# A change to a kernel

A Trainium2 kernel in raw Bass. Each change is traced through the code before it is run; then its result is given, and at the end why.

## The inputs

From the reference program:

~~~python
D_MODEL = 1024
BATCH = 1
SEQ = 1024
DEPTH = 2
HEAD_DIM = 64
N_MIX_HEADS = D_MODEL // HEAD_DIM
HEADS_A = (3 * N_MIX_HEADS) // 8
HEADS_B = (3 * N_MIX_HEADS) // 8
HEADS_C = N_MIX_HEADS - HEADS_A - HEADS_B
Q_LORA = D_MODEL // 4
KV_LORA = D_MODEL // 8
QK_NOPE = HEAD_DIM
QK_ROPE = HEAD_DIM // 2
V_DIM_A = HEAD_DIM
DILATED_PAIRS = ((128, 1), (512, 4), (2048, 16))
GRID_W = 64
NA_ROWS = 8
NA_COLS = 16
NA_QCOLS = 16
NA_KCOLS = 2 * NA_COLS
D_FF = 4 * D_MODEL
ROPE_THETA = 10000.0
Q_BLOCK = 128
NORM_EPS = 1e-6
NEG_INF = -1e30
COLS_A = Q_LORA + KV_LORA + QK_ROPE
COLS_B = 3 * HEADS_B * HEAD_DIM
COLS_C = 3 * HEADS_C * HEAD_DIM
IN_COLS = COLS_A + COLS_B + COLS_C
WIDTH_A = HEADS_A * V_DIM_A
WIDTH_B = HEADS_B * HEAD_DIM
WIDTH_C = HEADS_C * HEAD_DIM
MIX_WIDTH = WIDTH_A + WIDTH_B + WIDTH_C
kernel_name = "hybrid_mla_dilated_natten_encoder"
_drawn_inputs = setup_inputs
def setup_inputs(seed: int = 0) -> dict:
    key = jax.random.key(seed)
    ks = jax.random.split(key, 16)
    def normal(k, shape, scale):
        return jax.random.normal(k, shape, dtype=jnp.float32) * scale
    def gain(k, shape):
        return 1.0 + 0.02 * jax.random.normal(k, shape, dtype=jnp.float32)
    return {
        "x": normal(ks[0], (BATCH, SEQ, D_MODEL), 1.0),
        "g_mix": gain(ks[1], (DEPTH, D_MODEL)),
        "w_in": normal(ks[2], (DEPTH, D_MODEL, IN_COLS), D_MODEL ** -0.5),
        "q_norm": gain(ks[3], (DEPTH, Q_LORA)),
        "w_uq": normal(ks[4], (DEPTH, Q_LORA, HEADS_A * (QK_NOPE + QK_ROPE)), Q_LORA ** -0.5),
        "kv_norm": gain(ks[5], (DEPTH, KV_LORA)),
        "w_ukv": normal(ks[6], (DEPTH, KV_LORA, HEADS_A * (QK_NOPE + V_DIM_A)), KV_LORA ** -0.5),
        "rpb": normal(ks[7], (DEPTH, HEADS_C, 2 * NA_ROWS - 1, 2 * NA_COLS - 1), 0.1),
        "out_norm_a": gain(ks[8], (DEPTH, WIDTH_A)),
        "out_norm_b": gain(ks[9], (DEPTH, WIDTH_B)),
        "out_norm_c": gain(ks[10], (DEPTH, WIDTH_C)),
        "w_out": normal(ks[11], (DEPTH, MIX_WIDTH, D_MODEL), MIX_WIDTH ** -0.5),
        "g_mlp": gain(ks[12], (DEPTH, D_MODEL)),
        "w_mlp_in": normal(ks[13], (DEPTH, D_MODEL, D_FF), D_MODEL ** -0.5),
        "w_mlp_out": normal(ks[14], (DEPTH, D_FF, D_MODEL), D_FF ** -0.5),
        "g_final": gain(ks[15], (D_MODEL,)),
    }
def setup_inputs(seed=0):
    import zlib
    import numpy as np
    out = dict(_drawn_inputs(seed))
    spreads = {}
    factors = {'q_norm': 6.867,
     'kv_norm': 3.184,
     'out_norm_a': 5.173,
     'out_norm_b': 5.138,
     'out_norm_c': 5.828,
     'g_mlp': 3.05,
     'g_final': 2.871}
    for name, (base, spread) in spreads.items():
        noise = np.random.default_rng([zlib.crc32(name.encode()), seed]).standard_normal(out[name].shape)
        drawn = base * np.exp(spread * noise) if base else spread * noise
        out[name] = jnp.asarray(drawn.astype(out[name].dtype))
    for name, factor in factors.items():
        out[name] = (out[name] * factor).astype(out[name].dtype)
    return out
~~~

## The kernel

This version passes the check below. Parts that the changes do not touch are left out, as marked.

~~~python
import concourse.bass as bass
from concourse import mybir
from contextlib import ExitStack
P = 128
DEPTH = 2
SEQ = 1024
DM = 1024
DFF = 4096
HD = 64
HA, HB, HC = 6, 6, 4
NH = HA + HB + HC
QL, KVL, RA = 256, 128, 32
GRID_W = 64
# ... lines 14 to 18 left out
HI, LO = 0, 1
CA = QL + KVL + RA
# ... lines 21 to 26 left out
UQ = UQ_N + UQ_R
# ... lines 28 to 48 left out
CKR, CKC = 12, 32
CW = CKR * CKC
def c_cols(cb):
    return min(max(16 * cb - 8, 0), GRID_W - CKC)
def key_row0(half):
    return 4 * half
HEADS = [("A", h) for h in range(HA)] + [("B", HA + h) for h in range(HB)] + [("C", HA + HB + h) for h in range(HC)]
ITEMS = [(kind, h, i) for kind, h in HEADS for i in range(8)]
NI = len(ITEMS)
NB = NI // 4
GROUPS = []
ITEM_GROUPS = []
# ... lines 61 to 65 left out
NGR = len(GROUPS)
def schedule():
# ... lines 68 to 81 left out
    turned = ("bq", ST - 3)
    for s in range(ST + 3):
# ... lines 84 to 91 left out
        before, turned = turned, fill.get(s)
# ... lines 93 to 108 left out
    for s in range(ST):
        ev.append(("acc", "cqk", s))
        if s:
            ev.append(("turn", "cqk", s - 1))
        if s == 1:
            ev += split("cv")
    for s in range(ST):
        ev.append(("acc", "cv", s))
        if s == 1:
            ev.append(("turn", "cqk", ST - 1))
    return ev
EVENTS = schedule()
# ... lines 121 to 127 stand in the diff
STAGED = [e for e in ACCS if e[1] in ("bq", "bk", "uq", "ur", "uk", "cqk")]
VSTAGED = [e for e in ACCS if e[1] in ("uv", "bv", "cv")]
NSTG = 4
NTB = 4
NTS = 3
TURN = {"bq": ([P] * 3, F_BQ), "bk": ([P] * 3, F_BK), "uq": ([P] * 3, F_AQ), "uk": ([P] * 3, F_AK),
        "ur": ([P, 96], F_AR), "cqk": ([P] * 4, F_CQ), "lat": ([P] * 3, None)}
STORED = [e for e in TURNS if e[1] != "lat"]
def frees_before(n, act):
    return sum((e[1] in ACT_FREES) == act for e in ACCS[:n])
ACT_FREE_N, DVE_FREE_N = frees_before(len(ACCS), True), frees_before(len(ACCS), False)
def encoder(nc, x_in, wstream, gains, lat_gains, cos_in, sin_in, bias_b, bias_c, ident_in, pair_in, out):
# ... lines 140 to 146 stand in the diff
    top = (nc.sbuf_base + 31) // 32 * 32
    for name, size in [("R0", 32 * KB), ("H", 64 * KB), ("WS", 64 * KB), ("RAW", 16 * KB), ("HN", 8 * KB),
                       ("LAT", 13312), ("ROPE", 2 * KB), ("ID", 512 + 256), ("GB", 4 * KB), ("GL", 1536),
                       ("STAT", 2304 + 64)]:
        at[name] = top
        top += size
    def sb(name, shape, dt, region, offset=0):
        return nc.alloc_sbuf_tensor_at(name, shape, dt, offset=at[region] + offset)
    x = sb("x", [P, ST, DM], f32, "R0")
    hT = sb("hT", [P, 2, KT, SEQ], f32r, "H")
    ws = [sb(f"ws{k}", [P, 2, 4096], f32r, "WS", k * 32 * KB) for k in range(2)]
    w_up = [sb(f"w_up{k}", [P, 2, KT, FG], f32r, "WS", 32 * k * KB) for k in range(2)]
    w_dn = [sb(f"w_dn{k}", [P, 2, FT, DM], f32r, "WS", 32 * k * KB) for k in range(2)]
    hid = [sb(f"hid{k}", [P, 2, FT, SEQ], f32r, "WS", (16 + 32 * k) * KB) for k in range(2)]
# ... lines 161 to 166 left out
    pair = sb("pair", [P, HD], f32, "ID", 512)
    gB = sb("gB", [P, DM], f32, "GB")
    gL = sb("gL", [P, QL + KVL], f32, "GL")
    st_ss = sb("st_ss", [P, 4], f32, "STAT")
    st_sd = sb("st_sd", [P, 4], f32, "STAT", 32)
    st_rs = sb("st_rs", [P, 4], f32, "STAT", 64)
    sl_ss = sb("sl_ss", [P, 2, 2], f32, "STAT", 96)
    sl_sd = sb("sl_sd", [P, 2, 2], f32, "STAT", 128)
    sl_rs = sb("sl_rs", [P, 2, 2], f32, "STAT", 160)
    eps = sb("eps", [P, 1], f32, "STAT", 192)
    a_nm = sb("a_nm", [P, NI], f32, "STAT", 256 + 512)
    a_den = sb("a_den", [P, NI], f32, "STAT", 256 + 1024)
# ... lines 179 to 185 stand in the diff
    kR = sb("kR", [P, SEQ], f32r, "WS", 52 * KB)
    prob = sb("prob", [P, 2, 1024], f32, "WS", 20 * KB)
# ... lines 188 to 194 stand in the diff
    with ctx:
        ps = ctx.enter_context(nc.psum_tensor("ps", [P, 8, 512], f32))
        def sem(name):
            return ctx.enter_context(nc.semaphore(name))
        const_in = sem("const_in")
        eps_set = sem("eps_set")
        ident_loaded = sem("ident_loaded")
        x_loaded = [sem(f"x_loaded{t}") for t in range(ST)]
        gain_in = sem("gain_in")
        gl_in = sem("gl_in")
        gain_free = sem("gain_free")
        raw_in = [sem(f"raw_in{k}") for k in range(2)]
        split_hi = sem("split_hi")
        split_lo = sem("split_lo")
        ss_ready, sd_ready, hn_ready = sem("ss_ready"), sem("sd_ready"), sem("hn_ready")
        nt_done, nt_hi, nt_free = sem("nt_done"), sem("nt_hi"), sem("nt_free")
        acc_done = sem("acc_done")
# ... lines 212 to 218 stand in the diff
        tab_in, kr_in = sem("tab_in"), sem("kr_in")
        head_in = [sem(f"head_in{k}") for k in range(2)]
        value_in = [sem(f"value_in{k}") for k in range(2)]
# ... lines 222 to 228 stand in the diff
        fin_ready = sem("fin_ready")
        fin_out = [sem(f"fin_out{k}") for k in range(2)]
        TN = 3 * 2 * ST
        N_HN = 3 * ST
        passed = sem("passed")
        def hold(eng):
# ... lines 235 to 237 left out
        def unit_of(job, half):
            return 2 * JOBS.index(job) + half
# ... lines 240 to 242 left out
        def up_views(kind, w):
            s = ws[SLOT["up"]]
            uq = s[:, w, 0:2 * UQ].rearrange("p (k n) -> p k n", n=UQ)
# ... lines 246 to 251 left out
        def words(ap):
            return ap.bitcast(f32)
# ... lines 254 to 259 left out
        def _(sp):
# ... lines 261 to 295 left out
            def load_features(l, n):
# ... lines 297 to 300 left out
                hb = words(head[k][:, :])
                kh = h if kind == "A" else h - HA if kind == "B" else h - HA - HB
                fq = {"A": F_AQ, "B": F_BQ, "C": F_CQ}[kind] + kh * HD
                fk = {"A": F_AK, "B": F_BK, "C": F_CK}[kind] + kh * HD
                for part in range(2):
                    rows = slice(64 * part, 64 * part + 64)
                    sp.dma_start(hb[rows, 0:1024], feats[part, fq:fq + HD, :]).then_inc(head_in[k], 16)
                    for w in range(2):
                        sp.dma_start(hb[rows, 1024 * (1 + w):1024 * (2 + w)], feats[w, fk:fk + HD, :])\
                          .then_inc(head_in[k], 16)
                if kind == "A":
                    for q, w in enumerate((HI, HI, LO, LO)):
                        sp.dma_start(hb[32 * q:32 * q + 32, 3072:4096],
                                     feats[w, F_AR + kh * RA:F_AR + (kh + 1) * RA, :]).then_inc(head_in[k], 16)
# ... lines 315 to 334 stand in the diff
                    sp.wait_ge(tst_out[k], (l + 1) * 16 * TST_N[k])
                    hold(sp)
                for k in range(2):
                    sp.wait_ge(vst_out[k], (l + 1) * 16 * (len(VSTAGED) // 2))
                    hold(sp)
            def first_head(l, s, turn, vt):
                if s == 0:
                    sp.wait_ge(acc_done, l * len(ACCS) + job_end("cqk"))
# ... lines 343 to 346 left out
                    for k in range(2):
                        sp.wait_ge(vst_out[k], (l * (len(VSTAGED) // 2) + (vt - k + 1) // 2) * 16)
# ... lines 349 to 355 left out
            with sp.Fori(0, DEPTH) as l:
# ... lines 357 to 366 left out
                for e in EVENTS:
# ... lines 368 to 372 left out
                    elif e in STORED:
# ... lines 374 to 376 left out
                        cols = slice(e[2] * P, (e[2] + 1) * P)
                        widths, f0 = TURN[e[1]]
                        if e[1] == "ur":
                            for j, wd in enumerate(widths):
                                sp.dma_start(feats[:, f0 + j * P:f0 + j * P + wd, cols].rearrange("w p s -> p w s"),
                                             words(tst[0:wd, k, :, j, :])).then_inc(tst_out[k], 16)
                        elif e[1] == "cqk":
                            r = 2 * P // GRID_W * 8
                            for w in range(2):
# ... lines 386 to 391 left out
                                sp.dma_start(
                                    feats[w, F_CK:F_CK + 2 * P, cols].rearrange("(j p) s -> p j s", p=P),
                                    words(tst[:, k, w, 2:4, :])).then_inc(tst_out[k], 16)
                        else:
                            nj = len(widths)
                            for w in range(2):
                                sp.dma_start(
                                    feats[w, f0:f0 + nj * P, cols].rearrange("(j p) s -> p j s", p=P),
                                    words(tst[:, k, w, 0:nj, :])).then_inc(tst_out[k], 16)
# ... lines 401 to 403 left out
                sp.wait_ge(acc_done, l * len(ACCS) + job_end("cv"))
# ... lines 405 to 428 left out
                    sp.dma_start(out[t * P:(t + 1) * P, :], hn[:, t % 2, :]).then_inc(fin_out[t % 2], 16)
            for k in range(2):
                sp.wait_ge(fin_out[k], 16 * (ST // 2) * (DEPTH + 1))
        @block.gpsimd
        def _(pool):
            pool.memset(eps[:, :], EPS).then_inc(eps_set, 1)
# ... lines 435 to 445 stand in the diff
            def use_table(func):
                act.activation(st_sd[:, 3:4], eps[:, 0:1], func)
            use_table(ACT.Sqrt)
            def split_unit(l, u, dst):
                act.wait_ge(raw_in[u % 2], (l * (NU // 2) + u // 2 + 1) * 16)
                act.activation(dst, raw[:, u % 2, 0:dst.shape[-1]], ACT.Copy).then_inc(split_hi, 1)
            def split_job(l, job, half):
                j = JOBS.index(job)
                if 2 <= j < 7:
                    act.wait_ge(acc_done, l * len(ACCS) + job_end(JOBS[j - 2]))
                off = half * unit_len(job, 0)
                split_unit(l, unit_of(job, half), ws[SLOT[job]][:, HI, off:off + unit_len(job, half)])
            def norm_stats(l, base, t, src, groups):
# ... lines 459 to 463 left out
                act.drain()
                act.activation(st_sd[:, 0:len(groups)], st_ss[:, 0:len(groups)], ACT.Sqrt, bias=eps[:, 0:1])\
                   .then_inc(sd_ready, 1)
            def norm_hi(l, base, t):
                for hf in range(2):
                    n = 2 * (base + t) + hf
                    act.wait_ge(nt_done, l * TN + n + 1)
                    act.activation(hT[:, HI, 4 * hf:4 * hf + 4, t * P:(t + 1) * P],
                                   ps[:, 6 + hf, :].rearrange("p (k s) -> p k s", s=P), ACT.Copy).then_inc(nt_hi, 1)
# ... lines 473 to 491 left out
            with act.Fori(0, DEPTH) as l:
# ... lines 493 to 496 left out
                for e in EVENTS:
# ... lines 498 to 501 left out
                    elif e[0] == "acc":
                        kind, s = e[1], e[2]
                        bank = ps[:, acc % 4, :]
                        wd = width_of(kind)
                        if kind == "a":
                            act.wait_ge(acc_done, l * len(ACCS) + acc + 1)
                            act.activation(lat[:, s, :], bank[:, 0:CA], ACT.Copy)
                            act.drain()
# ... lines 510 to 515 left out
                            act.drain().then_inc(acc_free_act, 1)
                            act.activation(sl_sd[:, s % 2, :], sl_ss[:, s % 2, :], ACT.Sqrt, bias=eps[:, 0:1])\
                               .then_inc(lat_sd, 1)
                        elif kind in ("uq", "uk", "cqk"):
                            act.wait_ge(acc_done, l * len(ACCS) + acc + 1)
                            if stg >= NSTG:
                                act.wait_ge(turn_done, l * len(TURNS) + turn_of(stg - NSTG) + 1)
                            dst = stage[:, stg % NSTG, :]
                            if kind == "cqk":
                                act.activation(dst[:, 0:wd // 2], bank[:, 0:wd // 2], ACT.Copy, scale=-HD ** -0.5)
                                act.activation(dst[:, wd // 2:wd], bank[:, wd // 2:wd], ACT.Copy)
                            else:
                                act.activation(dst[:, 0:wd], bank[:, 0:wd], ACT.Copy,
                                               scale=(HD + RA) ** -0.5 if kind == "uq" else 1.0)
                            act.drain().then_inc(acc_free_act, 1)
                        elif e in VSTAGED:
                            act.wait_ge(acc_done, l * len(ACCS) + acc + 1)
                            if vt >= 2:
                                act.wait_ge(vst_out[vt % 2], (l * (len(VSTAGED) // 2) + vt // 2) * 16)
# ... lines 535 to 543 stand in the diff
                        acc += 1
                    else:
                        bank = ps[:, 4 + turn % NTB, :]
                        nj = len(TURN[e[1]][0])
                        act.wait_ge(turn_done, l * len(TURNS) + turn + 1)
                        if turn == 0:
                            act.wait_ge(parked, (l + 1) * 16 * ST)
                        if e[1] == "lat":
                            if e[2] >= 2:
                                act.wait_ge(acc_done, l * len(ACCS) + ACCS.index(("acc", "uv", e[2] - 2)) + 1)
                            act.activation(latT[:, e[2] % 2, HI, :, :],
                                           bank[:, 0:3 * P].rearrange("p (k s) -> p k s", s=P), ACT.Copy)\
                               .then_inc(turn_hi, 1)
                        else:
# ... lines 558 to 560 left out
                            if e[1] == "ur":
                                act.activation(tst[:, k, HI, 0, :], bank[:, 0:P], ACT.Copy)
                                act.activation(tst[0:96, k, HI, 1, :], bank[0:96, P:2 * P], ACT.Copy)
                                act.drain().then_inc(turn_hi, 1)
                            elif e[1] == "cqk":
                                for j in range(2):
                                    act.activation(by_block(tst[:, k, HI, j, :]), from_grid(bank, j), ACT.Copy)
                                act.activation(tst[:, k, HI, 2:4, :],
                                               bank[:, 2 * P:4 * P].rearrange("p (k s) -> p k s", s=P), ACT.Copy)
                                act.drain().then_inc(turn_hi, 1)
                            else:
                                act.activation(tst[:, k, HI, 0:nj, :],
                                               bank[:, 0:nj * P].rearrange("p (k s) -> p k s", s=P), ACT.Copy)\
                                   .then_inc(turn_hi, 1)
                            st_turn += 1
                        turn += 1
                for i in range(NI + 8):
                    if 2 <= i < NI + 2:
                        it = i - 2
                        b = it // 4
# ... lines 581 to 591 stand in the diff
                        act.wait_ge(mx_ready, l * NI + i + 1)
                        if i >= 2:
                            act.wait_ge(t_done, l * NGR + ITEM_GROUPS[i - 2][-1] + 1)
                        s_in = ps[:, 2 * (i % 2):2 * (i % 2) + 2, :].rearrange("p a b -> p (a b)")[:, 0:wd]
                        act.activation(prob[:, i % 2, 0:wd], s_in, ACT.Exp, bias=a_nm[:, i:i + 1],
                                       scale=1.0 if kind == "A" else -1.0,
                                       accum_out=a_den[:, i:i + 1]).then_inc(p_ready, 1)
                    if i == NI:
                        use_table(ACT.Sqrt)
                    n4, part = divmod(i + 2 - 8 * (HA + HB), 4)
                    if 0 <= n4 < 2 * HC:
                        if part == 0:
                            act.wait_ge(biasc_in[n4 % 2], (l * HC + n4 // 2 + 1) * 16)
                        bias = biasC[n4 % 2][:, part, :]
                        act.activation(bias, bias, ACT.Copy, scale=-1.0).then_inc(biasc_neg, 1)
                    if i >= 9 and (i - 9) % 4 == 0 and (i - 9) // 4 < NB:
                        b = (i - 9) // 4
                        act.wait_ge(pv_done, l * NB + b + 1)
# ... lines 610 to 615 left out
                        else:
                            act.wait_ge(mg_done, l * NMG + merges_before(b - b % 2))
                            for c in range(2):
                                cb = 2 * (b % 2) + c
                                src = ps[:, 6 + b % 2, c * 256:(c + 1) * 256].rearrange("p (r c) -> p r c", c=16)
                                dst = oT[:, :].rearrange("p (r c) -> p r c", c=GRID_W)[:, :, 16 * cb:16 * cb + 16]
                                act.activation(dst, src, ACT.Copy)
                            act.drain().then_inc(ot_ready, 1)
# ... lines 624 to 639 left out
                def relus(tile0, first=False):
                    for k in range(4):
# ... lines 642 to 646 left out
                        act.activation(rbuf[:, k % 2, :], ps[:, k % 2, :], ACT.Relu).then_inc(relu_done, 1)
                first = frees_before(len(ACCS) - ST, False)
                def second_norm(t):
                    if t == 1:
                        act.wait_ge(acc_done, l * len(ACCS) + job_end("o0"))
                        raw_wait((0, 0))
                        hi_up(0, 0)
                    act.wait_ge(acc_free_dve, l * DVE_FREE_N + first + t + 1)
# ... lines 655 to 678 left out
        def _(dve):
# ... lines 680 to 683 left out
            def rest(out_lo, full, hi):
                return dve.tensor_tensor(out_lo, full, words(hi), ALU.subtract)
            def split_job(l, job, half):
# ... lines 687 to 692 left out
                rest(s[:, LO, off:off + n], raw[:, u % 2, 0:n], s[:, HI, off:off + n]).then_inc(split_lo, 1)
            def norm_scale(l, base, t, src, groups):
                dve.wait_ge(sd_ready, l * N_HN + base + t + 1)
                dve.reciprocal(st_rs[:, 0:len(groups)], st_sd[:, 0:len(groups)])
                dve.drain()
# ... lines 698 to 700 left out
                dve.drain().then_inc(hn_ready, 1)
                if t == ST - 1:
                    dve.drain().then_inc(gain_free, 1)
            def norm_lo(l, base, t):
                for hf in range(2):
                    dve.wait_ge(nt_hi, l * TN + 2 * (base + t) + hf + 1)
                    cols = slice(t * P, (t + 1) * P)
                    rest(hT[:, LO, 4 * hf:4 * hf + 4, cols], ps[:, 6 + hf, :].rearrange("p (k s) -> p k s", s=P),
                         hT[:, HI, 4 * hf:4 * hf + 4, cols]).then_inc(nt_free, 1)
# ... lines 710 to 717 left out
            def rope(dst, src, s, nh, half, scale):
# ... lines 719 to 727 left out
                dve.drain()
                dve.tensor_tensor(o[:, :, 0, :], a[:, :, 0, :], b[:, :, 1, :], ALU.subtract)
                return dve.tensor_tensor(o[:, :, 1, :], b[:, :, 0, :], a[:, :, 1, :], ALU.add)
            def split_a(l, half):
                n = unit_len("a", half)
                off = half * unit_len("a", 0)
                dve.wait_ge(split_hi, l * NU + NU + half + 1)
                s = ws[SLOT["a"]]
                rest(s[:, LO, off:off + n], raw[:, half, 0:n], s[:, HI, off:off + n]).then_inc(split_lo, 1)
# ... lines 737 to 741 left out
            with dve.Fori(0, DEPTH) as l:
# ... lines 743 to 746 left out
                for e in EVENTS:
                    if e[0] == "split":
                        split_job(l, e[1], e[2])
                    elif e[0] == "acc":
                        kind, s = e[1], e[2]
                        bank = ps[:, acc % 4, :]
                        wd = width_of(kind)
                        if kind == "a":
# ... lines 755 to 760 left out
                            dve.drain()
# ... lines 762 to 766 left out
                            dve.drain().then_inc(lat_ready, 1)
                        elif kind in ("bq", "bk", "ur"):
                            dve.wait_ge(acc_done, l * len(ACCS) + acc + 1)
                            if stg == 0:
                                dve.wait_ge(parked, (l + 1) * 16 * ST)
                            if stg >= NSTG:
                                dve.wait_ge(turn_done, l * len(TURNS) + turn_of(stg - NSTG) + 1)
                            dst = stage[:, stg % NSTG, :]
                            if kind == "ur":
                                rope(dst[:, 0:wd], bank[:, 0:wd], s, HA, RA // 2, (HD + RA) ** -0.5)
                                dve.tensor_copy(dst[:, wd:wd + RA], lat[:, s, QL + KVL:CA])
# ... lines 778 to 790 stand in the diff
                    else:
                        bank = ps[:, 4 + turn % NTB, :]
                        nj = len(TURN[e[1]][0])
                        dve.wait_ge(turn_hi, l * len(TURNS) + turn + 1)
                        if e[1] == "lat":
                            rest(latT[:, e[2] % 2, LO, :, :], bank[:, 0:3 * P].rearrange("p (k s) -> p k s", s=P),
                                 latT[:, e[2] % 2, HI, :, :]).then_inc(turn_lo, 1)
                        else:
                            k = st_turn % NTS
                            if e[1] == "ur":
                                rest(tst[:, k, LO, 0, :], bank[:, 0:P], tst[:, k, HI, 0, :])
                                rest(tst[0:96, k, LO, 1, :], bank[0:96, P:2 * P], tst[0:96, k, HI, 1, :])
                                dve.drain().then_inc(turn_lo, 1)
                            elif e[1] == "cqk":
# ... lines 805 to 809 left out
                                dve.drain().then_inc(turn_lo, 1)
                            else:
                                rest(tst[:, k, LO, 0:nj, :], bank[:, 0:nj * P].rearrange("p (k s) -> p k s", s=P),
                                     tst[:, k, HI, 0:nj, :]).then_inc(turn_lo, 1)
                            st_turn += 1
                        turn += 1
                for i in range(NI + 12):
                    if i < NI:
                        kind, h, q = ITEMS[i]
                        wd = CW if kind == "C" else SEQ
# ... lines 820 to 836 left out
                    if 1 <= i <= NI and ITEMS[i - 1][0] == "C":
                        it = i - 1
                        dve.wait_ge(p_ready, l * NI + it + 1)
                        dve.reciprocal(a_rd[:, it:it + 1], a_den[:, it:it + 1])
                        dve.drain()
                        dve.tensor_scalar(prob[:, it % 2, 0:CW], prob[:, it % 2, 0:CW], a_rd[:, it:it + 1], None,
                                          ALU.mult).then_inc(pn_ready, 1)
# ... lines 844 to 856 stand in the diff
                        if b == 0:
                            for k in range(NTS):
                                dve.wait_ge(tst_out[k], (l + 1) * 16 * TST_N[k])
                            for k in range(2):
                                dve.wait_ge(vst_out[k], (l + 1) * 16 * (len(VSTAGED) // 2))
                        dve.wait_ge(mg_done, l * NMG + merges_before(b + 1))
                        cols = slice(h * HD, (h + 1) * HD)
                        if kind == "C":
                            dve.tensor_copy(O[:, :, cols],
                                            ps[:, 6 + b % 2, :].rearrange("p (t d) -> p t d", d=HD))\
                               .then_inc(o_ready, 1)
                        else:
                            dve.reciprocal(a_rd[:, 4 * b:4 * b + 4], a_den[:, 4 * b:4 * b + 4])
                            dve.drain()
# ... lines 871 to 875 left out
                def residual(l, acc, nh, s):
                    if nh == 0:
                        dve.wait_ge(x_loaded[s], (l + 2) * 16)
                    dve.wait_ge(acc_done, l * len(ACCS) + acc + 1)
                    cols = slice(nh * 512, nh * 512 + 512)
                    dve.tensor_tensor(x[:, s, cols], ps[:, acc % 4, :], x[:, s, cols], ALU.add)\
                       .then_inc(acc_free_dve, 1)
# ... lines 883 to 893 left out
                def lo_up(u, n, place):
                    dve.wait_ge(split_hi, l * NU + MLP0 + n + 1)
                    rest(w_up[place][:, LO, :, :].rearrange("p k n -> p (k n)"), raw[:, u, :],
                         w_up[place][:, HI, :, :].rearrange("p k n -> p (k n)")).then_inc(split_lo, 1)
# ... lines 898 to 907 left out
                def lo_down(u, n, place):
                    dve.wait_ge(split_hi, l * NU + MLP0 + n + 1)
                    rest(w_dn[place][:, LO, :, :].rearrange("p k n -> p (k n)"), raw[:, u, :],
                         w_dn[place][:, HI, :, :].rearrange("p k n -> p (k n)")).then_inc(split_lo, 1)
                def hidden(tile0, slot, free):
                    for k in range(4):
# ... lines 914 to 919 left out
                        dve.drain()
                        sh, ft = k // 2, k % 2
                        cols = slice(sh * 512, sh * 512 + 512)
                        dve.tensor_copy(hid[slot][:, HI, ft, cols], vbuf[:, k % 2, :])
                        dve.drain()
                        rest(hid[slot][:, LO, ft, cols], vbuf[:, k % 2, :], hid[slot][:, HI, ft, cols])\
                            .then_inc(hid_ready, 1)
                def residual_down(tile0, m):
                    s, nh = m // 2, m % 2
                    dve.wait_ge(down_tile, tile0 + m + 1 + 16)
                    cols = slice(nh * 512, nh * 512 + 512)
# ... lines 931 to 959 left out
        def _(pe):
# ... lines 961 to 964 left out
            def norm_turn(l, base, t):
                pe.wait_ge(hn_ready, l * N_HN + base + t + 1)
                for hf in range(2):
                    n = 2 * (base + t) + hf
                    pe.wait_ge(nt_free, l * TN + n + 1)
                    for k in range(4):
                        last = pe.transpose(ps[:, 6 + hf, k * P:(k + 1) * P],
                                            hn[:, t % 2, (4 * hf + k) * P:(4 * hf + k + 1) * P], ident[:, :])
                    last.then_inc(nt_done, 1)
            def acc_wait(l, acc):
                if acc >= 4:
                    if ACCS[acc - 4][1] in ACT_FREES:
                        pe.wait_ge(acc_free_act, l * ACT_FREE_N + frees_before(acc - 3, True))
                    else:
                        pe.wait_ge(acc_free_dve, l * DVE_FREE_N + frees_before(acc - 3, False))
            def project(l, acc, kind, s):
                job = JOB_OF.get(kind, kind)
                j = JOBS.index(job)
                if s == 0 and kind != "ur" and kind != "uv":
                    pe.wait_ge(split_lo, l * NU + unit_of(job, kind == "uk") + 1 + 2)
                acc_wait(l, acc)
                wd = width_of(kind)
# ... lines 987 to 996 left out
                for n, (a, b) in enumerate(mms):
                    if s == 0 and job != "up" and n == len(mms) // 2:
                        pe.wait_ge(split_lo, l * NU + unit_of(job, 1) + 1 + 2)
                    last = pe.matmul(out_, a, b, start=(n == 0), stop=(n == len(mms) - 1))
                last.then_inc(acc_done, 1)
# ... lines 1002 to 1004 left out
            with pe.Fori(0, DEPTH) as l:
                acc = turn = 0
                for e in EVENTS:
                    if e[0] == "acc":
# ... lines 1009 to 1011 left out
                        if kind == "uq":
                            pe.wait_ge(turn_lo, l * len(TURNS) + TURNS.index(("turn", "lat", s)) + 1)
# ... lines 1014 to 1019 left out
                    elif e[0] == "turn":
# ... lines 1021 to 1023 left out
                        if kind == "lat":
                            pe.wait_ge(lat_ready, l * ST + s + 1)
                            src = lat[:, s, :]
                        else:
                            se = ("acc", kind, s)
                            n = ACCS.index(se)
                            if kind in ACT_FREES:
                                pe.wait_ge(acc_free_act, l * ACT_FREE_N + frees_before(n + 1, True))
                            else:
                                pe.wait_ge(acc_free_dve, l * DVE_FREE_N + frees_before(n + 1, False))
                            src = stage[:, STAGED.index(se) % NSTG, :]
                        for j, wd in enumerate(TURN[kind][0]):
                            last = pe.transpose(ps[0:wd, 4 + turn % NTB, j * P:(j + 1) * P], src[:, j * P:j * P + wd],
                                                ident[:, :])
                        last.then_inc(turn_done, 1)
                        turn += 1
                pe.wait_ge(kr_in, (l + 1) * 16 * 4)
                def scores(i):
                    kind, h, q = ITEMS[i]
                    n = i // 8
                    hb = head[n % 2]
                    if i % 8 == 0:
                        done = sum(HEAD_DMAS[kd] for kd, _ in HEADS[n % 2:n + 1:2])
                        pe.wait_ge(head_in[n % 2], (l * HEAD_N[n % 2] + done) * 16)
                    if i >= 2:
                        pe.wait_ge(p_ready, l * NI + i - 1)
                    else:
                        pe.wait_ge(acc_free_dve, l * DVE_FREE_N + frees_before(job_end("cv") - 2 + 2 * i, False))
                    b0 = 2 * (i % 2)
                    if kind == "C":
                        cb, hf = q // 2, q % 2
                        grid = [hb[:, c * 1024:(c + 1) * 1024].rearrange("p (r c) -> p r c", c=GRID_W)
                                for c in range(3)]
                        qt = hb[:, 256 * cb + P * hf:256 * cb + P * (hf + 1)]
                        r0, c0 = key_row0(hf), c_cols(cb)
                        mm = [(qt, grid[1 + w][:, r0:r0 + CKR, c0:c0 + CKC]) for w in range(2)]
                        for k, (a, b) in enumerate(mm):
                            last = pe.matmul(ps[:, b0, 0:CW], a, b, start=(k == 0), stop=(k == 1))
                    else:
                        for kh in range(2):
                            cols = slice(kh * 512, kh * 512 + 512)
                            qt = hb[:, q * P:(q + 1) * P]
                            mm = [(qt, hb[:, 1024 * (1 + w):1024 * (2 + w)][:, cols]) for w in range(2)]
                            if kind == "A":
                                mm.append((hb[:, 3072 + q * P:3072 + (q + 1) * P], kR[:, cols]))
                            for k, (a, b) in enumerate(mm):
                                last = pe.matmul(ps[:, b0 + kh, :], a, b, start=(k == 0), stop=(k == len(mm) - 1))
                    last.then_inc(s_done, 1)
                def turns(i):
                    kind, h, q = ITEMS[i]
                    if i == 0:
                        pe.wait_ge(turn_lo, (l + 1) * len(TURNS))
                    if kind == "C":
                        pe.wait_ge(pn_ready, l * 8 * HC + i - 8 * (HA + HB) + 1)
# ... lines 1078 to 1085 stand in the diff
                            last = pe.transpose(ps[:, 4 + g % 2, j * P:(j + 1) * P], prob[:, i % 2, c:c + P],
                                                ident[:, :])
# ... lines 1088 to 1097 stand in the diff
                        if b >= 2:
# ... lines 1099 to 1118 stand in the diff
                    kind, h, q = ITEMS[4 * b]
                    pe.wait_ge(ot_ready, l * NB + b + 1)
                    for k in range(8 if kind == "C" else 4):
                        c = k * P + (0 if kind == "C" else (b % 2) * 512)
                        last = pe.matmul(ps[:, 6 + b % 2, k * HD:(k + 1) * HD], oT[:, c:c + P], pair[:, :],
                                         start=True, stop=True)
                    last.then_inc(mg_done, 1)
# ... lines 1126 to 1147 left out
                def up(g, unit, first):
                    pe.wait_ge(split_lo, l * NU + MLP0 + unit + 1 + 2)
                    for sh in range(2):
                        for ft in range(FT):
                            k = 2 * sh + ft
                            if first and k == 0:
                                pe.wait_ge(acc_free_dve, (l + 1) * DVE_FREE_N - 2)
# ... lines 1155 to 1161 left out
                            for kt in range(KT):
                                for w1, w2 in PASSES:
                                    last = pe.matmul(ps[:, k % 2, :], w_up[0 if first else 1][:, w1, kt, ft * P:(ft + 1) * P],
# ... lines 1165 to 1167 left out
                            last.then_inc(up_tile, 1)
                def down(g, slot, unit, last_group=False):
                    pe.wait_ge(split_lo, l * NU + MLP0 + unit + 1 + 2)
                    pe.wait_ge(hid_ready, l * 4 * NG + 4 * g + 4 + 2)
                    for s in range(ST):
                        for nh in range(2):
                            m = 2 * s + nh
                            pe.wait_ge(down_free, l * 16 * NG + 16 * g + m + 1)
                            for ft in range(FT):
                                for w1, w2 in PASSES:
                                    last = pe.matmul(ps[:, 2 + m % 4, :], hid[slot][:, w1, ft, s * P:(s + 1) * P],
# ... lines 1179 to 1181 left out
                            last.then_inc(down_tile, 1)
# ... lines 1183 to 1197 left out
    return sum(stores_of(e) for e in STORED[k:n:NTS])
TST_N = [sum(stores_of(e) for e in STORED[k::NTS]) for k in range(NTS)]
TST_BEFORE = [stores_before(n % NTS, n) for n in range(len(STORED))]
HEAD_DMAS = {"A": 6 + 4, "B": 6, "C": 6}
VALUE_DMAS = {"A": 1, "B": 1, "C": 16}
HEAD_N = [sum(HEAD_DMAS[kd] for kd, _ in HEADS[k::2]) for k in range(2)]
VALUE_N = [sum(VALUE_DMAS[kd] for kd, _ in HEADS[k::2]) for k in range(2)]
MERGED = [ITEMS[4 * b][0] != "C" or b % 2 == 1 for b in range(NB)]
NMG = sum(MERGED)
def merged(b):
    return b < NB and MERGED[b]
def merges_before(b):
    return sum(MERGED[:b])
# ... lines 1211 to 1216 stand in the diff
    return (3, q % 2) if kind == "C" else (4, 4 * half)
def _pack_unit(w, n0):
    import numpy as np
    r, n = w.shape
    flat = np.ascontiguousarray(w.reshape(r // P, P, n).transpose(1, 0, 2)).reshape(P, -1)
    full = np.zeros((P, ULEN), np.float32)
    full[:, :flat.shape[1]] = flat
    return full
def _weight_stream(w_in, w_uq, w_ukv, w_out, w1, w2):
    import numpy as np
    ca, cb = CA, 3 * HB * HD
    b0, c0 = ca, ca + cb
    cols = {"a": (0, ca), "bq": (b0, b0 + 384), "bk": (b0 + 384, b0 + 768), "bv": (b0 + 768, b0 + 1152),
            "cqk": (c0, c0 + 512), "cv": (c0 + 512, c0 + 768)}
    out = np.zeros((DEPTH * NU + 2, P, ULEN), np.float32)
    for l in range(DEPTH):
# ... lines 1233 to 1235 left out
        uq = w_uq[l].reshape(QL, HA, HD + RA)
        uq = np.concatenate([uq[:, :, :HD].reshape(QL, -1), uq[:, :, HD:].reshape(QL, -1)], axis=1)
# ... lines 1238 to 1250 left out
def _rotary():
    import numpy as np
    half = HD // 2
# ... lines 1254 to 1262 left out
def _bias_c(rpb):
    import numpy as np
    item = np.arange(8)
    cb, hf = item // 2, item % 2
# ... lines 1267 to 1306 left out
~~~

## The check

Each version is built for the chip and then run in the instruction-level simulator with its race detector on. The run must end, and the outputs must be finite and agree with the reference within bounds. A version can fail by a data race, a semaphore race, a deadlock, NaN or inf, wrong values, a read of memory that it has not written, or a refusal by the build. The simulator fills memory that was never written with NaN and refuses most reads of bytes that still belong to an earlier tile.

## Change 1, to the kernel above

~~~diff
--- before.py
+++ after.py
@@ -121,7 +121,7 @@
 JOB_OF = {"uq": "up", "ur": "up", "uk": "up", "uv": "up"}
 OUT_TILES = [("acc", o, s) for o in ("o0", "o1") for s in range(ST)]
 ACCS = [e for e in EVENTS if e[0] == "acc"] + OUT_TILES
-ACT_FREES = ("a", "uq", "uk", "cqk")
+ACT_FREES = ("a", "uq", "uk", "cqk", "uv", "bv", "cv")
 TURNS = [e for e in EVENTS if e[0] == "turn"]
 def job_end(job):
     return max(n for n, e in enumerate(ACCS) if JOB_OF.get(e[1], e[1]) == job) + 1
@@ -140,7 +140,7 @@
     f32, f32r = mybir.dt.float32, mybir.dt.float32r
     ALU, ACT, AX = mybir.AluOpType, mybir.ActivationFunctionType, mybir.AxisListType
     feats = nc.dram_tensor("feats", [2, NF, SEQ], f32).ap()
-    values = nc.dram_tensor("values", [SEQ, NH * 2 * HD], f32).ap()
+    values = nc.dram_tensor("values", [SEQ, NH * HD], f32).ap()
     x_park = nc.dram_tensor("x_park", [ST, P, DM], f32).ap()
     KB = 1024
     at = {}
@@ -179,7 +179,7 @@
     a_rd = sb("a_rd", [P, NI], f32, "STAT", 256 + 1536)
     tst = sb("tst", [P, NTS, 2, 4, P], f32r, "R0")
     latT = sb("latT", [P, 2, 2, 3, P], f32r, "R0", 12 * KB)
-    vst = sb("vst", [P, 2, 6, 2 * HD], f32r, "R0", 18 * KB)
+    vst = sb("vst", [P, 2, 6, HD], f32, "R0", 18 * KB)
     stage = sb("stage", [P, NSTG, 512], f32, "R0", 24 * KB)
     O = sb("O", [P, ST, DM], f32, "R0")
     head = [sb(f"head{k}", [P, 5 * 1024], f32r, "WS", (32 - 32 * k) * KB) for k in range(2)]
@@ -188,7 +188,9 @@
     oT = sb("oT", [P, 1024], f32, "WS", 28 * KB)
     biasC = [sb("biasC0", [P, 4, CW], f32, "HN"), sb("biasC1", [P, 4, CW], f32, "WS", 56 * KB)]
     tabB = sb("tabB", [P, 1920], f32, "LAT")
-    pT = sb("pT", [P, 2, 2, 8, 512], f32r, "H")
+    pT = sb("pT", [P, 2, 8, 512], f32, "H")
+    v_dense = [sb(f"v_dense{k}", [P, 8, HD], f32, "WS", (32 - 32 * k + 16) * KB) for k in range(2)]
+    v_grid = [sb(f"v_grid{k}", [P, 16, HD], f32, "WS", (32 - 32 * k + 12) * KB) for k in range(2)]
     rbuf = sb("rbuf", [P, 2, 512], f32, "HN")
     vbuf = sb("vbuf", [P, 2, 512], f32, "HN", 4 * KB)
     ctx = ExitStack()
@@ -212,7 +214,6 @@
         acc_free_act, acc_free_dve = sem("acc_free_act"), sem("acc_free_dve")
         lat_sd, lat_ready = sem("lat_sd"), sem("lat_ready")
         turn_done, turn_hi, turn_lo = sem("turn_done"), sem("turn_hi"), sem("turn_lo")
-        v_hi = sem("v_hi")
         tst_out = [sem(f"tst_out{k}") for k in range(NTS)]
         vst_out = [sem(f"vst_out{k}") for k in range(2)]
         parked = sem("parked")
@@ -222,7 +223,7 @@
         biasc_neg = sem("biasc_neg")
         biasc_in = [sem(f"biasc_in{k}") for k in range(2)]
         s_done, mx_ready, p_ready, pn_ready = sem("s_done"), sem("mx_ready"), sem("p_ready"), sem("pn_ready")
-        t_done, t_hi, t_lo = sem("t_done"), sem("t_hi"), sem("t_lo")
+        t_done, pt_act, pt_dve = sem("t_done"), sem("pt_act"), sem("pt_dve")
         pv_done, ot_ready, mg_done, o_ready = sem("pv_done"), sem("ot_ready"), sem("mg_done"), sem("o_ready")
         up_tile, relu_done, hid_ready = sem("up_tile"), sem("relu_done"), sem("hid_ready")
         down_tile, down_free = sem("down_tile"), sem("down_free")
@@ -315,20 +316,18 @@
             def load_values(l, n):
                 kind, h = HEADS[n]
                 k = n % 2
-                hb = words(head[k][:, :])
                 if n >= 2:
                     sp.wait_ge(pv_done, l * NB + 2 * (n - 1))
                 if kind != "C":
-                    sp.dma_start(hb[:, 4096:5120].rearrange("p (t d) -> p t d", d=P),
-                                 values[:, h * P:(h + 1) * P].rearrange("(t p) d -> p t d", p=P))\
+                    sp.dma_start(v_dense[k][:, :, :],
+                                 values[:, h * HD:(h + 1) * HD].rearrange("(t p) d -> p t d", p=P))\
                       .then_inc(value_in[k], 16)
                 else:
                     grid = values.rearrange("(r c) d -> r c d", c=GRID_W)
                     for cb in range(4):
                         for rr in range(4):
-                            dst = hb[32 * rr:32 * rr + 32, 3072 + 512 * cb:3072 + 512 * (cb + 1)]
-                            src = grid[rr:rr + 13:4, c_cols(cb):c_cols(cb) + CKC, h * P:(h + 1) * P]
-                            sp.dma_start(dst.rearrange("c (g d) -> c g d", d=P),
+                            src = grid[rr:rr + 13:4, c_cols(cb):c_cols(cb) + CKC, h * HD:(h + 1) * HD]
+                            sp.dma_start(v_grid[k][32 * rr:32 * rr + 32, 4 * cb:4 * cb + 4, :],
                                          src.rearrange("g c d -> c g d")).then_inc(value_in[k], 16)
             def stores_done(l):
                 for k in range(NTS):
@@ -435,11 +434,11 @@
             with pool.Fori(0, DEPTH) as l:
                 for vt, e in enumerate(VSTAGED):
                     k = vt % 2
-                    pool.wait_ge(acc_free_dve, l * DVE_FREE_N + frees_before(ACCS.index(e) + 1, False))
+                    pool.wait_ge(acc_free_act, l * ACT_FREE_N + frees_before(ACCS.index(e) + 1, True))
                     hold(pool)
                     h0, nh = {"uv": (0, HA), "bv": (HA, HB), "cv": (HA + HB, HC)}[e[1]]
-                    pool.dma_start(values[e[2] * P:(e[2] + 1) * P, h0 * P:(h0 + nh) * P],
-                                   words(vst[:, k, 0:nh, :].rearrange("p h d -> p (h d)"))).then_inc(vst_out[k], 16)
+                    pool.dma_start(values[e[2] * P:(e[2] + 1) * P, h0 * HD:(h0 + nh) * HD],
+                                   vst[:, k, 0:nh, :].rearrange("p h d -> p (h d)")).then_inc(vst_out[k], 16)
         @block.scalar
         def _(act):
             act.wait_ge(eps_set, 1)
@@ -535,9 +534,9 @@
                             elif vt == 0:
                                 act.wait_ge(parked, (l + 1) * 16 * ST)
                             nh = wd // HD
-                            act.activation(vst[:, vt % 2, 0:nh, 0:HD],
+                            act.activation(vst[:, vt % 2, 0:nh, :],
                                            bank[:, 0:wd].rearrange("p (h d) -> p h d", d=HD), ACT.Copy)\
-                               .then_inc(v_hi, 1)
+                               .then_inc(acc_free_act, 1)
                             vt += 1
                         if e in STAGED:
                             stg += 1
@@ -581,11 +580,12 @@
                         if it % 4 == 0 and b >= 2:
                             act.wait_ge(pv_done, l * NB + b - 1)
                         for g in ITEM_GROUPS[it]:
-                            act.wait_ge(t_done, l * NGR + g + 1)
-                            nk, k0 = group_keys(g)
-                            act.activation(pT[:, b % 2, HI, k0:k0 + nk, (it % 4) * P:(it % 4 + 1) * P],
-                                           ps[:, 4 + g % 2, 0:nk * P].rearrange("p (k s) -> p k s", s=P), ACT.Copy)\
-                               .then_inc(t_hi, 1)
+                            if on_act(g):
+                                act.wait_ge(t_done, l * NGR + g + 1)
+                                nk, k0 = group_keys(g)
+                                act.activation(pT[:, b % 2, k0:k0 + nk, (it % 4) * P:(it % 4 + 1) * P],
+                                               ps[:, 4 + g % 2, 0:nk * P].rearrange("p (k s) -> p k s", s=P),
+                                               ACT.Copy).then_inc(pt_act, 1)
                     if i < NI:
                         kind = ITEMS[i][0]
                         wd = CW if kind == "C" else SEQ
@@ -778,13 +778,6 @@
                             else:
                                 rope(dst[:, 0:wd], bank[:, 0:wd], s, HB, HD // 2, -HD ** -0.5 if kind == "bq" else 1.0)
                             dve.drain().then_inc(acc_free_dve, 1)
-                        elif e in VSTAGED:
-                            dve.wait_ge(v_hi, l * len(VSTAGED) + vt + 1)
-                            nh = wd // HD
-                            rest(vst[:, vt % 2, 0:nh, HD:2 * HD], bank[:, 0:wd].rearrange("p (h d) -> p h d", d=HD),
-                                 vst[:, vt % 2, 0:nh, 0:HD])
-                            dve.drain().then_inc(acc_free_dve, 1)
-                            vt += 1
                         if e in STAGED:
                             stg += 1
                         acc += 1
@@ -844,13 +837,15 @@
                     if 2 <= i < NI + 2:
                         it = i - 2
                         b = it // 4
+                        if it % 4 == 0 and b >= 2:
+                            dve.wait_ge(pv_done, l * NB + b - 1)
                         for g in ITEM_GROUPS[it]:
-                            dve.wait_ge(t_hi, l * NGR + g + 1)
-                            nk, k0 = group_keys(g)
-                            cols = slice((it % 4) * P, (it % 4 + 1) * P)
-                            rest(pT[:, b % 2, LO, k0:k0 + nk, cols],
-                                 ps[:, 4 + g % 2, 0:nk * P].rearrange("p (k s) -> p k s", s=P),
-                                 pT[:, b % 2, HI, k0:k0 + nk, cols]).then_inc(t_lo, 1)
+                            if not on_act(g):
+                                dve.wait_ge(t_done, l * NGR + g + 1)
+                                nk, k0 = group_keys(g)
+                                dve.tensor_copy(pT[:, b % 2, k0:k0 + nk, (it % 4) * P:(it % 4 + 1) * P],
+                                                ps[:, 4 + g % 2, 0:nk * P].rearrange("p (k s) -> p k s", s=P))\
+                                   .then_inc(pt_dve, 1)
                     if i >= 12 and (i - 12) % 4 == 0 and merged((i - 12) // 4):
                         b = (i - 12) // 4
                         kind, h, q = ITEMS[4 * b]
@@ -1078,8 +1073,10 @@
                     else:
                         pe.wait_ge(p_ready, l * NI + i + 1)
                     for k, g in enumerate(ITEM_GROUPS[i]):
-                        if g >= 2:
-                            pe.wait_ge(t_lo, l * NGR + g - 1)
+                        if g >= 2 and on_act(g - 2):
+                            pe.wait_ge(pt_act, l * copies(NGR, True) + copies(g - 1, True))
+                        elif g >= 2:
+                            pe.wait_ge(pt_dve, l * copies(NGR, False) + copies(g - 1, False))
                         nk, _ = group_keys(g)
                         for j in range(nk):
                             c = (4 * k + j) * P
@@ -1088,10 +1085,11 @@
                         last.then_inc(t_done, 1)
                 def weigh(b, part):
                     kind, h, q = ITEMS[4 * b]
-                    hb = head[(b // 2) % 2]
                     bank = ps[:, 6 + b % 2, :]
                     if part == 0:
-                        pe.wait_ge(t_lo, l * NGR + ITEM_GROUPS[4 * b + 3][-1] + 1)
+                        turned = ITEM_GROUPS[4 * b + 3][-1] + 1
+                        pe.wait_ge(pt_act, l * copies(NGR, True) + copies(turned, True))
+                        pe.wait_ge(pt_dve, l * copies(NGR, False) + copies(turned, False))
                         n, k = b // 2, b // 2 % 2
                         done = sum(VALUE_DMAS[kd] for kd, _ in HEADS[k:n + 1:2])
                         pe.wait_ge(value_in[k], (l * VALUE_N[k] + done) * 16)
@@ -1099,20 +1097,20 @@
                             pe.wait_ge(o_ready, l * NMG + merges_before(b - 1))
                             pe.wait_ge(ot_ready, l * NB + b - 1)
                     if kind == "C":
-                        c, w = part // 2, part % 2
+                        c = part // 2
                         cb = q // 2 + c
-                        for n, (g, a, z) in enumerate(((1, 0, 256), (2, 0, 256), (0, 0, 128), (3, 128, 256))):
-                            v = hb[:, 3072 + (4 * cb + g) * P:3072 + (4 * cb + g + 1) * P]
-                            last = pe.matmul(bank[:, c * 256 + a:c * 256 + z], v,
-                                             pT[:, b % 2, w, g, c * 256 + a:c * 256 + z],
-                                             start=(w == 0 and n == 0), stop=(w == 1 and n == 3),
-                                             skip_group_check=True)
+                        for g, a, z in (((1, 0, 256), (2, 0, 256)), ((0, 0, 128), (3, 128, 256)))[part % 2]:
+                            half = 0 if g < 2 else 64
+                            last = pe.matmul(bank[half:half + 64, c * 256 + a:c * 256 + z],
+                                             v_grid[(b // 2) % 2][:, 4 * cb + g, :],
+                                             pT[:, b % 2, g, c * 256 + a:c * 256 + z],
+                                             start=(part % 2 == 0), stop=(part % 2 == 1), skip_group_check=True)
                     else:
                         for kt in (2 * part, 2 * part + 1):
-                            for w in range(2):
-                                last = pe.matmul(bank, hb[:, 4096 + kt * P:4096 + (kt + 1) * P],
-                                                 pT[:, b % 2, w, kt, :], start=(part == 0 and kt == 0 and w == 0),
-                                                 stop=(part == 3 and kt == 7 and w == 1))
+                            half = 64 * (kt % 2)
+                            last = pe.matmul(bank[half:half + 64, :], v_dense[(b // 2) % 2][:, kt, :],
+                                             pT[:, b % 2, kt, :], start=(part == 0), stop=(part == 3),
+                                             skip_group_check=True)
                     if part == 3:
                         last.then_inc(pv_done, 1)
                 def merge(b):
@@ -1211,6 +1209,11 @@
 def turn_of(stg):
     e = STAGED[stg]
     return TURNS.index(("turn", e[1], e[2]))
+def on_act(g):
+    it, half = GROUPS[g]
+    return ITEMS[it][0] == "C" or half == 0
+def copies(n, act):
+    return sum(on_act(g) == act for g in range(n))
 def group_keys(g):
     it, half = GROUPS[g]
     kind, h, q = ITEMS[it]
~~~

### Trace

1. Hunks in order.
   - `ACT_FREES` gains "uv", "bv", "cv".
   - DRAM `values` is halved to one f32 copy.
   - `vst` becomes [P,2,6,HD] f32.
   - `pT` becomes [P,2,8,512] f32. `v_dense` and `v_grid` are placed in WS.
   - `v_hi` is removed. `t_hi`/`t_lo` become `pt_act`/`pt_dve`.
   - `load_values` targets the new tensors.
   - Pool stores wait on `acc_free_act`.
   - The ScalarE value copy increments `acc_free_act`.
   - ScalarE copies only the `on_act` groups to `pT`.
   - The VectorE value branch is deleted.
   - VectorE copies the other groups and gains a `pv_done` wait.
   - PE `turns` and `weigh` use the new semaphores, and `weigh` writes partition halves.
   - `on_act` and `copies` are added.

2. Space. `pT` takes 2*8*512*4 = 32 KB of the 64 KB in H. `v_dense[0]` is at WS 48–50 KB and `v_dense[1]` at 16–18 KB. `v_grid[0]` is at 44–48 KB and `v_grid[1]` at 12–16 KB. An A head uses columns 0..4095 of `head[0]`, which is 32–48 KB, so `v_dense[0]` begins just past it. A C head uses 3072 columns, 32–44 KB, and `v_grid[0]` begins at 44. `prob` is at 20–28 KB and `kR` at 52 KB. No live overlap appears.

3. Are old values overwritten too early? `load_values` for n=2 waits for `pv_done` at 2, so head 0's batches 0 and 1 are done. For n=12 it waits for 22, so head 10 is finished. Head 10 is of kind B and reads no columns from 3072 on. This closes with `sp.wait_ge(pv_done, l * NB + 2 * (n - 1))`.

4. Value staging. At vt=0 ScalarE waits for `parked`; from vt=2 it waits for `vst_out`. The activation's own increment signals completion, and the Pool store waits for `frees_before(ACCS.index(e) + 1, True)`. ScalarE processes accumulators in order, so the count identifies this copy. The destination slice is 64 columns per head and the DRAM row has NH*64, matching both loads. The removed VectorE wait on `v_hi` guarded only the deleted subtraction; O's later write still waits for `vst_out`.

5. Matmul operands. `v_dense[:, kt, :]` is K=128, M=64 in f32, and the moving operand is 512 columns of f32. Both sit in SBUF, and one output bank is used. Output starts at partition 0 or 64, legal column tiles. In part 0, kt=0 starts partitions 0–63 and kt=1 starts 64–127. The Trainium skill's PSUM page says `first_mm` clears the bank only on the quadrants written, so these two starts do not harm each other. Parts 1 to 3 accumulate, ending with kt=6 and 7.

6. C batches. Part 0 starts g=1 in the lower half and g=2 in the upper half over all 256 columns. Part 1 adds g=0 on columns 0–127 and g=3 on 128–255. Part 2 starts again in the same bank for columns 256–511. Does that spoil the first half? Only bits are cleared, and columns 0–255 receive no later matmul. Even items fill keys 0–2 and odd items 1–3, through `(3, q % 2)`, so every slice read is written. The `pair` product used to add the high and low value halves; now it adds two partial key sums. All 128 rows are written before that.

7. `pT` counts. Group 0 goes to ScalarE and group 1 to VectorE for A/B; all C groups go to ScalarE. NGR = 12*8*2 + 32 = 224, so copies are 128 on ScalarE and 96 on VectorE per layer. For g=2 PE waits for `copies(1, True)` = 1; for g=3 for `copies(2, False)` = 1. For g=223, g-2=221 is a C group and the wait is `copies(222, True)` = 126, which includes group 221. `weigh(0, 0)` needs groups 0..7: 4 and 4. Both copiers wait for `pv_done` before reusing a slot at b≥2.

8. Reclassification: every user of `frees_before` must be reread. Ten kinds of eight tiles precede OUT_TILES, so `job_end("cv")` = 80. Of those, VectorE now frees bq, bk and ur: 24. With 16 output tiles, `DVE_FREE_N` = 40. `first` = 24 + 8 = 32, correct for the second output half. `acc_wait(80)` sees cv 4 in ACT_FREES and takes the ScalarE count. The MLP's `(l + 1) * DVE_FREE_N - 2` still counts output tiles.

9. `scores(i)` for i<2 was not altered: `pe.wait_ge(acc_free_dve, l * DVE_FREE_N + frees_before(job_end("cv") - 2 + 2 * i, False))`. The last tiles are accs 76..79 = cv 4..7 in banks 0,1,2,3. Before the change i=0 waited for 24+16+6 = 46 frees, covering cv 4 and 5, and i=1 for 48, covering cv 6 and 7. Now both targets are 24. These come from bq, bk and ur, long finished, and say nothing of ScalarE's cv copies.

10. Does something else order them? `acc_wait(79)` reaches cv 3 (acc 75) only. The last event is acc cv 7; the last cqk turn comes after cv 1 and waits for a cqk tile. Thus PE may leave acc 79 with ScalarE still reading banks 0–3. It then waits for `kr_in` and `head_in[0]`. These are DMA completions of kR and head 0's A features. `first_head` opens with a wait on `acc_done` for cqk, and the later wait for cv is on `acc_done`, signalled by PE itself, not by ScalarE's reader. The lines issuing the kR load are left out, so a hidden dependence on cv stores cannot be wholly excluded; its data needs none.

11. Item 1 follows at once: `i % 8 == 0` is false and `i >= 2` is false, so no head or `p_ready` wait applies. It writes banks 2 and 3, last read by ScalarE as cv 6 and cv 7. From i=2 `p_ready` does order PE after all ScalarE event work, too late for the first two items. The second layer repeats this with target 40+24 = 64. Timing may often let ScalarE finish during the score matmuls, but no shown wait requires it.

12. Could `turns(0)` help? It waits for `turn_lo` and `p_ready`, but concerns banks 4 and 5 and runs after score 0. The `turn_lo` increments cover cqk turns, the last of them after cv 1, and not the copies of cv 4..7, so it does not order scores 0 or 1 either.

13. Weighing: layout, operand rules, accumulation and copy counts hold. The stale free wait leaves PE writes to banks 0–3 unordered against ScalarE's reads of cv 4..7. The forecast is a race report at the first scores of layer 0, ahead of any numeric fault; the remaining doubt is an unshown ordering through the DMA loads.

Verdict before the run: it fails with a data race (chance of passing: 14 in 100).

### Result

The version failed with a data race.

~~~text
PsumBankConflict: PSUM bank conflict (core 0): PE WRITE(ps) and the earlier Activation READ(ps) both use PSUM bank 0, partitions 0-31, and nothing orders them: the earlier instruction is Activation instruction #213 and engine PE is only synchronized with Activation instructions through #212.
Prior Instruction I-2268 : ACT Activation wait:S[vst_out0]>=R[Activation_tmp_2265] out=[dt.float32@vst_80_set:[[768, 128], [1, 256]]] in=[dt.float32@ps_set:[[4096, 128], [1, 256]], 0, 1, 0] func=ActivationFunctionType.Copy  update:S[acc_free_act]++1
Current Instruction I-9903 :  PE Matmult wait:S[acc_free_dve]>=R[PE_tmp_9231] out=[dt.float32@ps_set:[[4096, 128], [1, 512]]] in=[dt.float32r@head0_83_set+1024:[[5120, 128], [1, 512]], dt.float32r@head0_83_set:[[5120, 128], [1, 128]]] start_tensor_calc=True stop_tensor_calc=False tile_size=(128, 128) tile_position=(0, 0) 
~~~

## Trying a fix

Step 9 found this fault. The Current Instruction is score item 0's first matmul, I-9903, waiting on `acc_free_dve`. The Prior Instruction, I-2268 (Activation #213), is ScalarE's copy of cv 4 from bank 0. Its `acc_free_act` increment is what `scores` must count: 54 for item 0, 56 for item 1.

~~~diff
--- before.py
+++ after.py
@@ -1044,5 +1044,5 @@
                         pe.wait_ge(p_ready, l * NI + i - 1)
                     else:
-                        pe.wait_ge(acc_free_dve, l * DVE_FREE_N + frees_before(job_end("cv") - 2 + 2 * i, False))
+                        pe.wait_ge(acc_free_act, l * ACT_FREE_N + frees_before(job_end("cv") - 2 + 2 * i, True))
                     b0 = 2 * (i % 2)
                     if kind == "C":
~~~

Seven kinds of eight tiles give `ACT_FREE_N` = 56, so the targets are 54 and 56 in layer 0, 110 and 112 in layer 1. They cover cv 4 and 5, then cv 6 and 7, and ScalarE reaches them without needing a score, so no deadlock arises. The remaining risk is a second fault behind the first, in the half-array weighing or in a left-out wait; the printed `pT` counts and layouts look sound. Chance of passing: 88 in 100.

The patched version passed the check.

The run confirms that the wait closes the race in both layers, and that the counts and layouts it shares with the change pass in the simulator; the patched version was not run on a chip. The patch cures the fault. It adds no more order than the two score items need and gives up no part of the change. The printed lines show no other place to mend.

## Why change 1 failed

In the kernel before the change, VectorE issued the value-tile increments among those that `scores(i)` counts after `dve.wait_ge(v_hi, ...)`. That wait placed ScalarE's read of the bank before them, so one wait on `acc_free_dve` covered both readers.

The rule comes from the Trainium skill's PSUM page: a TensorE write and a ScalarE read of one bank and quadrant must be ordered. If they overlap on a chip, the page gives a `PSUM_COLLISION` error and wrong data.

The trace in hindsight. The forecast before the run was right. Step 9 decided it with the target "24" for both items, and step 10 showed that `acc_wait(79)` stops at cv 3. One sentence of step 4 is false: the removed VectorE wait on `v_hi` did not guard "only the deleted subtraction". It also gave the order that `scores(i)` relied on. Step 10 left one doubt on unprinted lines: whether the kR or head loads carry a hidden dependence on the cv copies. The message settles it for bank 0. The item 1 case of step 11, banks 2 and 3, is not named by the message. The patched version covers it through the same edited wait.

To carry over. When a PSUM reader moves to another engine and its free count to another semaphore, check every wait on the old semaphore, including hand-written ones at phase boundaries outside the common wait helper. A wait that must cover the moved reader needs an order that comes from the new engine. A recomputed count on the old semaphore, as the 24 here, does not give it.
